# A change to a kernel

A Trainium2 kernel in raw Bass. Each change is traced through the code before it is run; then its result is given, and at the end why.

## The inputs

From the reference program:

~~~python
D_MODEL = 1024
BATCH = 1
SEQ = 256
DEPTH = 2
D_MIX = D_MODEL
GLA_WIDTH = D_MODEL // 4
N_GLA_HEADS = 4
GLA_DV = GLA_WIDTH // N_GLA_HEADS
GLA_DK = GLA_DV // 2
GLA_Q = N_GLA_HEADS * GLA_DK
GLA_V = N_GLA_HEADS * GLA_DV
GLA_RANK = 16
GATE_TEMP = 16.0
GLA_CHUNK = 64
DIFF_WIDTH = D_MODEL // 2
DIFF_DQK = 64
N_DIFF_HEADS = DIFF_WIDTH // (2 * DIFF_DQK)
DIFF_DV = 2 * DIFF_DQK
DIFF_QK = N_DIFF_HEADS * 2 * DIFF_DQK
DIFF_V = N_DIFF_HEADS * DIFF_DV
Q_BLOCK = 128
NUM_BUCKETS = 32
MAX_DISTANCE = 128
CONV_CH = D_MODEL // 4
CONV_K = 31
D_FF = 2816
PLE_DIM = 256
NORM_EPS = 1e-6
IN_SPLIT_SIZES = (GLA_Q, GLA_Q, GLA_V, GLA_V, GLA_RANK, GLA_RANK,
                  DIFF_QK, DIFF_QK, DIFF_V, CONV_CH, CONV_CH)
D_IN = GLA_Q * 2 + GLA_V * 2 + GLA_RANK * 2 + DIFF_QK * 2 + DIFF_V + CONV_CH * 2
kernel_name = "hybrid_gla_diffattn_conformer_encoder"
_drawn_inputs = setup_inputs
def setup_inputs(seed: int = 0) -> dict:
    key = jax.random.key(seed)
    ks = iter(jax.random.split(key, 40))
    def nrm(shape, scale):
        return jax.random.normal(next(ks), shape, jnp.float32) * scale
    def gain(shape):
        return 1.0 + 0.1 * jax.random.normal(next(ks), shape, jnp.float32)
    L = DEPTH
    return {
        "x": nrm((BATCH, SEQ, D_MODEL), 1.0),
        "p": nrm((DEPTH, BATCH, SEQ, PLE_DIM), 1.0),
        "ffn1_norm": gain((L, D_MODEL)),
        "ffn1_w_gate": nrm((L, D_MODEL, D_FF), D_MODEL ** -0.5),
        "ffn1_w_up": nrm((L, D_MODEL, D_FF), D_MODEL ** -0.5),
        "ffn1_w_down": nrm((L, D_FF, D_MODEL), D_FF ** -0.5),
        "mix_norm": gain((L, D_MODEL)),
        "w_in": nrm((L, D_MODEL, D_IN), D_MODEL ** -0.5),
        "w_out": nrm((L, D_MIX, D_MODEL), D_MIX ** -0.5),
        "gla_gk_up_f": nrm((L, GLA_RANK, GLA_Q), GLA_RANK ** -0.5),
        "gla_gk_bias_f": nrm((L, GLA_Q), 0.1),
        "gla_gk_up_b": nrm((L, GLA_RANK, GLA_Q), GLA_RANK ** -0.5),
        "gla_gk_bias_b": nrm((L, GLA_Q), 0.1),
        "gla_out_norm": gain((L, GLA_DV)),
        "diff_q_norm": gain((L, DIFF_DQK)),
        "diff_k_norm": gain((L, DIFF_DQK)),
        "diff_lambda": nrm((L, 4, DIFF_DQK), 0.1),
        "diff_out_norm": gain((L, DIFF_DV)),
        "rel_bias": nrm((NUM_BUCKETS, N_DIFF_HEADS, 2), 0.5),
        "conv_dw_w": nrm((L, CONV_K, CONV_CH), CONV_K ** -0.5),
        "conv_dw_b": nrm((L, CONV_CH), 0.02),
        "conv_norm_g": gain((L, CONV_CH)),
        "conv_norm_b": nrm((L, CONV_CH), 0.02),
        "ffn2_norm": gain((L, D_MODEL)),
        "ffn2_w_gate": nrm((L, D_MODEL, D_FF), D_MODEL ** -0.5),
        "ffn2_w_up": nrm((L, D_MODEL, D_FF), D_MODEL ** -0.5),
        "ffn2_w_down": nrm((L, D_FF, D_MODEL), D_FF ** -0.5),
        "ple_norm": gain((L, D_MODEL)),
        "ple_w_gate": nrm((L, D_MODEL, D_MODEL), D_MODEL ** -0.5),
        "ple_w_proj": nrm((L, PLE_DIM, D_MODEL), PLE_DIM ** -0.5),
    }
def setup_inputs(seed=0):
    import zlib
    import numpy as np
    out = dict(_drawn_inputs(seed))
    spreads = {}
    factors = {'gla_gk_bias_f': 6.095,
     'gla_gk_bias_b': 6.301,
     'conv_dw_b': 4.321,
     'conv_norm_b': 7.814,
     'ple_norm': 2.776}
    for name, (base, spread) in spreads.items():
        noise = np.random.default_rng([zlib.crc32(name.encode()), seed]).standard_normal(out[name].shape)
        drawn = base * np.exp(spread * noise) if base else spread * noise
        out[name] = __import__('jax').numpy.asarray(drawn.astype(out[name].dtype))
    for name, factor in factors.items():
        out[name] = (out[name] * factor).astype(out[name].dtype)
    return out
~~~

## The kernel

This version passes the check below. Parts that the changes do not touch are left out, as marked.

~~~python
from contextlib import ExitStack
import numpy as np
import concourse.bass as bass
from concourse import mybir
P = 128
DEPTH, SEQ, D = 2, 256, 1024
D_FF, D_IN, PLE_DIM = 2816, 2848, 256
TOKS = SEQ // P
KD = D // P
HEADS, DK, DV, CHUNK = 4, 32, 64, 64
DIFF_DQK, DIFF_DV = 64, 128
CONV_K, CONV_PAD = 31, 15
BUCKETS, MAX_DISTANCE = 32, 128
EPS = 1e-6
C_Q, C_K, C_V, C_O, C_LOW, C_DQ, C_DK, C_DV, C_CA, C_CG = 0, 128, 256, 512, 768, 800, 1312, 1824, 2336, 2592
# ... lines 16 to 20 left out
M_BM, M_RST, M_TRI, M_N = 0, 256, 768, 1280
# ... lines 22 to 38 left out
def trunk(nc, x, pt, gains, small, consts, masks, rel, w_gate, w_up, w_down, w_in, w_out, ple_gate, ple_proj, out,
# ... lines 40 to 45 left out
    at = [16512]
    def place(name, shape, dt=f32, offset=None):
        n = 4 * int(np.prod(shape[1:]))
        n += -n % 32
        if offset is None:
            offset = at[0]
            at[0] += n
        return nc.alloc_sbuf_tensor_at(name, shape, dt, offset=offset)
# ... lines 54 to 59 left out
    a1_at = at[0]
# ... lines 61 to 63 left out
    XS = place("XS", [P, TOKS, 512])
    ACC = XS
    SQ = place("SQ", [P, TOKS, 512])
    h_at = at[0]
    H = place("H", [P, 3, TOKS, 256])
    SG = place("SG", [P, TOKS, 256])
    GB = place("GB", [P, D])
    PT = place("PT", [P, 2, SEQ])
    PTS = [place(f"PT{s}", [P, 2, SEQ], f32r) for s in ("hi", "lo")]
    SM = place("SM", [P, S_N])
    CN = place("CN", [P, K_N])
    CM = place("CM", [P, M_N])
    wb_at = at[0]
    WB = place("WB", [P, 8, WIN])
    U = place("U", [P, 2, SEQ + 2 * CONV_PAD])
    STAT = place("STAT", [P, 128])
    assert at[0] <= 229344, at[0]
    PJ = place("PJ", [P, TOKS, D_IN], offset=ht_at)
    g_at = ht_at + 4 * TOKS * D_IN
    QK = place("QK", [P, 2, SEQ], offset=g_at)
    B = place("B", [P, 2, SEQ], offset=g_at + 2048)
    GA = place("GA", [P, 2, SEQ], offset=g_at + 2 * 2048)
    EP = place("EP", [P, 2, SEQ], offset=g_at + 3 * 2048)
    EN = place("EN", [P, 2, SEQ], offset=g_at + 4 * 2048)
    KET = place("KET", [P, 4, P], offset=g_at + 5 * 2048)
    LOW = place("LOW", [32, SEQ], offset=g_at + 6 * 2048)
    ST = place("ST", [P, 2, 3, 256], offset=g_at + 6 * 2048 + 1024)
    TG = place("TG", [P, 2, 256], offset=g_at + 6 * 2048 + 1024 + 6144)
    assert g_at + 6 * 2048 + 1024 + 6144 + 2048 <= ht_at + 2 * 4 * (D_FF // P) * SEQ
    VR = place("VR", [P, SEQ], offset=g_at + 4 * 2048)[:]
    AS = [place(f"AS{h}", [P, 512], offset=a0_at + 2048 * h) for h in range(4)]
    YC = place("YC", [P, 2, SEQ], offset=a0_at + 8192)
    DIAG = [place("DIAG0", [P, 2 * TAPS_PE[0], P], offset=g_at), place("DIAG1", [P, 2 * TAPS_PE[1], P], offset=a0_at + 10240)]
# ... lines 97 to 103 stand in the diff
    ident = CN[:, K_ID:K_ID + P]
    SS = STAT[:, 0:4]
    MS = STAT[:, 4:6]
    RS = STAT[:, 6:8]
    TT = STAT[:, 8:16]
    DC = STAT[:, 16:24]
    QS = STAT[:, 24:40]
    KS = STAT[:, 40:56]
    MX = STAT[:, 56:60]
    NX = STAT[:, 60:64]
    SUMS = STAT[:, 64:80]
    RC = STAT[:, 80:96]
    CF = STAT[:, 96:98]
    NLAM = STAT[:, 98:99]
    LE = STAT[:, 99:101]
    YS = STAT[:, 104:112]
    ZS = STAT[:, 112:120]
    LD = STAT[:, 120:122]
    bank = [nc.alloc_psum_tensor(f"bank{i}", [P, 512], f32) for i in range(8)]
    with ExitStack() as ctx:
        class Signal:
            def __init__(self, name, per_layer, primed=0):
                self.sem = ctx.enter_context(nc.semaphore(name))
                self.per_layer, self.primed = per_layer, primed
            def at(self, layer, n):
                return layer * self.per_layer + (self.primed + n)
        passed = {e: ctx.enter_context(nc.semaphore(f"passed_{e}")) for e in ("sp", "pool", "dve")}
        raw_ready = [Signal(f"raw_ready{i}", 32 * (UNITS // RING)) for i in range(RING)]
        hi_ready = Signal("hi_ready", UNITS)
        lo_ready = Signal("lo_ready", UNITS, RING)
        w_used = Signal("w_used", UNITS, RING)
        x_loaded = ctx.enter_context(nc.semaphore("x_loaded"))
        x_rest_loaded = ctx.enter_context(nc.semaphore("x_rest_loaded"))
# ... lines 137 to 157 left out
        silu_ready = Signal("silu_ready", 2 * 2 * CHUNKS)
        h_ready = Signal("h_ready", 2 * 2 * CHUNKS, 6)
        act_step = Signal("act_step", act_steps)
        dve_step = Signal("dve_step", dve_steps)
        proj_ready = Signal("proj_ready", 12)
        cg_tanh = Signal("cg_tanh", 2)
        conv_u = Signal("conv_u", 2)
        conv_uT = Signal("conv_uT", 1)
        conv_in = Signal("conv_in", 1)
        conv_step = Signal("conv_step", 2 * sum(TAPS_AT) + 1)
        diag_ready = Signal("diag_ready", 2)
        conv_pe = Signal("conv_pe", 1)
        ln_mean = Signal("ln_mean", 1)
        ln_centred = Signal("ln_centred", 1)
        ln_sq = Signal("ln_sq", 1)
        ln_var = Signal("ln_var", 1)
        ln_sd = Signal("ln_sd", 1)
        ln_rstd = Signal("ln_rstd", 1)
        ln_y = Signal("ln_y", 1)
        conv_tanh = Signal("conv_tanh", 1)
        conv_act = Signal("conv_act", 1)
        conv_hi = Signal("conv_hi", 1)
        conv_lo = Signal("conv_lo", 1)
        qk_T = Signal("qk_T", 1)
        qk_ready = Signal("qk_ready", 1)
        low_T = Signal("low_T", 1)
        low_ready = Signal("low_ready", 1)
        z_psum = Signal("z_psum", 1)
        z_abs = Signal("z_abs", 1)
        z_min = Signal("z_min", 1)
        z_log = Signal("z_log", 1)
        b_ready = Signal("b_ready", 1)
# ... lines 190 to 198 stand in the diff
        gla_a = Signal("gla_a", 4)
        ds_psum = Signal("ds_psum", 4)
        ds_read = Signal("ds_read", 4)
        st_ready = Signal("st_ready", 1)
        gla_o = Signal("gla_o", 2)
        gla_sq = Signal("gla_sq", 2)
        gla_ms = Signal("gla_ms", 1)
        gla_sd = Signal("gla_sd", 1)
        gla_y = Signal("gla_y", 1)
        dqk_sq = Signal("dqk_sq", 2)
        dqk_ms = Signal("dqk_ms", 2)
        dqk_sd = Signal("dqk_sd", 2)
        dqk_n = Signal("dqk_n", 2)
        dqk_T = Signal("dqk_T", 4)
        dqk_ready = Signal("dqk_ready", 4)
        lam_d = Signal("lam_d", 1)
        lam_e = Signal("lam_e", 1)
        sc_psum = Signal("sc_psum", 4)
        sc_biased = Signal("sc_biased", 4)
        p_ready = Signal("p_ready", 4)
        w_ready = Signal("w_ready", 4)
        wT_psum = Signal("wT_psum", 4)
        wT_ready = Signal("wT_ready", 4)
        o_psum = Signal("o_psum", 4)
        o_scaled = Signal("o_scaled", 1)
        o_sq = Signal("o_sq", 1)
        o_ms = Signal("o_ms", 1)
        o_sd = Signal("o_sd", 1)
        o_y = Signal("o_y", 1)
        pt_hi = Signal("pt_hi", 1)
        pt_lo = Signal("pt_lo", 1)
        pg_tanh = Signal("pg_tanh", 4)
        pg_mul = Signal("pg_mul", 4)
        wg_v = w_gate.rearrange("j l (k p) n -> (j l) p k n", p=P)
        wu_v = w_up.rearrange("j l (k p) n -> (j l) p k n", p=P)
        wd_v = w_down.rearrange("j l (k p) n -> j l p k n", p=P)
        win_v = w_in.rearrange("l (k p) n -> l p k n", p=P)
        wout_v = w_out.rearrange("l (k p) n -> l p k n", p=P)
        pg_v = ple_gate.rearrange("l (k p) n -> l p k n", p=P)
        pp_v = ple_proj.rearrange("l (k p) n -> l p k n", p=P)
        OUT_K = ((0, 1, 6, 7), (2, 3, 4, 5))
        unit_words = {}
        for f in (0, 1):
            for c in range(2 * CHUNKS):
                unit_words[U_FFN[f] + c] = 2048
            for d in range(14):
                unit_words[U_FFN[f] + 22 + d] = 512 * DOWN[d % 7]
        for g, (_, n) in enumerate(GROUPS):
# ... lines 247 to 252 stand in the diff
            return slice(512 * half, 512 * half + 512)
        def n_gu(f, c):
            return f * (CHUNKS + 2 + 8) + c
        N_DOWN = (CHUNKS, 2 * CHUNKS + 10)
        N_IN, N_OUT = CHUNKS + 2, CHUNKS + 8
        N_PG = 2 * CHUNKS + 12
        ENDS = {1: [(N_DOWN[0] + h, U_FFN[0] + 22 + 7 * h + 6) for h in (0, 1)],
                2: [(N_OUT + h, U_OUT + 2 + h) for h in (0, 1)],
                3: [(N_DOWN[1] + h, U_FFN[1] + 22 + 7 * h + 6) for h in (0, 1)],
                4: [(N_PG + h, U_PG + 2 * h + 1) for h in (0, 1)]}
        ACC_PAIR = {1: (PAIR[2], PAIR[0]), 2: (PAIR[0], PAIR[1]), 3: (PAIR[2], PAIR[1]), 4: (PAIR[1], PAIR[1])}
        PP_PAIR = (PAIR[0], PAIR[2])
        def product_done(layer, n_first, last_unit, tok):
            if tok == 0:
                return gemm_tok0.sem, gemm_tok0.at(layer, n_first + 1)
            return w_used.sem, w_used.at(layer, last_unit + 1)
        block = ctx.enter_context(nc.Block())
        @block.sync
        def _(sp):
            sp.dma_start(CN[:], consts).then_inc(const_loaded, 16)
            sp.dma_start(X[:, :, xhalf(0)], x[:, :, xhalf(0)]).then_inc(x_loaded, 16)
            layer = 0
            def load(us, i, pieces):
                sp.wait_ge(lo_ready.sem, lo_ready.at(layer, 6 * i + (us + 1 - RING)))
                sp.sem_inc(passed["sp"], 1)
                for dst, src in pieces:
                    sp.dma_start(dst, src).then_inc(raw_ready[us % RING].sem, 16)
            def slot(us, k, n):
                return raw[us % RING][:, 0:k * n].rearrange("p (k n) -> p k n", k=k)
            def chunk(cs, i, u0, row):
                n0 = 768 * i + 256 * cs
                for kh in (0, 1):
# ... lines 285 to 289 left out
            with sp.Fori(0, DEPTH) as layer:
                def ffn(f):
# ... lines 292 to 298 left out
                    for half in (0, 1):
                        k0 = 0
                        for d, n in enumerate(DOWN):
# ... lines 302 to 307 left out
                for g, (c0, n) in enumerate(GROUPS):
# ... lines 309 to 313 left out
                for kh in (0, 1):
                    for half in (0, 1):
                        u = U_OUT + 2 * kh + half
                        s = slot(u, 4, 512)
                        load(u, 0, [(s[:, 2 * j:2 * j + 2],
                                     wout_v[layer, :, OUT_K[kh][2 * j]:OUT_K[kh][2 * j] + 2, xhalf(half)])
                                    for j in (0, 1)])
                ffn(1)
                s = slot(U_PP, 2, 1024)
                load(U_PP, 0, [(s[:, j:j + 1], pp_v[layer, :, j:j + 1, :]) for j in (0, 1)])
                for half in (0, 1):
                    for kh in (0, 1):
                        u = U_PG + 2 * half + kh
                        s = slot(u, 4, 512)
                        load(u, 0, [(s[:, 2 * j:2 * j + 2], pg_v[layer, :, 4 * kh + 2 * j:4 * kh + 2 * j + 2, xhalf(half)])
                                    for j in (0, 1)])
                chunk(0, 0, UNITS, layer + 1)
            for half in (0, 1):
                for tok in (0, 1):
                    sp.wait_ge(x_half.sem, x_half.at(DEPTH - 1, 12 + 2 * half + tok + 1))
                    sp.dma_start(out[:, tok, xhalf(half)], X[:, tok, xhalf(half)]).then_inc(y_stored, 16)
            sp.wait_ge(y_stored, 64)
        @block.gpsimd
        def _(pool):
            pool.dma_start(ON[:], rel).then_inc(once_loaded, 16)
            pool.dma_start(GB[:], gains[0:1, :].partition_broadcast(P)).then_inc(gain_ready.sem, 16)
            pool.wait_ge(rt_copied, 1)
            pool.wait_ge(hi_ready.sem, 20)
            pool.dma_start(scratch.ap(), RT[:].unsqueeze(1).to_broadcast([8, P, 512])).then_inc(rel_stored, 16)
            pool.wait_ge(rel_stored, 16)
            pool.dma_start(WB[:], bass.AP(scratch, P - 1, [[511, P], [512 * P, 8], [1, WIN]])).then_inc(rel_loaded, 16)
            pool.dma_start(CM[:], masks).then_inc(masks_loaded, 16)
            with pool.Fori(0, DEPTH) as layer:
# ... lines 347 to 368 stand in the diff
                            nc.gpsimd.memset(AS[h][:], 0.0).then_inc(as_zero.sem, 1)
        @block.scalar
        def _(act):
            one, eps = CN[:, K_ONE1:K_ONE1 + 1], CN[:, K_EPS:K_EPS + 1]
            act.wait_ge(const_loaded, 16)
            act.wait_ge(rel_psum, 1)
            nc.scalar.activation(RT[:], bank[0][0:8, :], ACT.Copy).then_inc(rt_copied, 1)
            layer = 0
            chain = [0]
            def link(ins):
                chain[0] += 1
                ins.then_inc(act_step.sem, 1)
                act.wait_ge(act_step.sem, act_step.at(layer, chain[0]))
            def split(u, i=0):
                act.wait_ge(w_used.sem, w_used.at(layer, 6 * i + (u + 1 - RING)))
                act.wait_ge(raw_ready[u % RING].sem, raw_ready[u % RING].at(layer, 64 * i + 32 * (u // RING + 1)))
                n = unit_words[u]
                nc.scalar.activation(whi[u % RING][:, 0:n], raw[u % RING][:, 0:n], ACT.Copy).then_inc(hi_ready.sem, 1)
            def fill_hi(dst, n, b, gain=1.0):
                act.wait_ge(tp_full.sem, tp_full.at(layer, n + 1))
                src = bank[b][:]
                if len(dst.shape) == 3:
                    src = src.rearrange("p (k t) -> p k t", k=dst.shape[1])
                nc.scalar.activation(dst, src, ACT.Copy, scale=gain).then_inc(tp_hi.sem, 1)
            def norm_fill(q, j, A):
                half, tok = j // 2, j % 2
                fill_hi(A[0][:, 4 * half:4 * half + 4, P * tok:P * tok + P], F_NORM[q] + j, 4 + tok)
            def square(q, half, tok):
                act.wait_ge(x_half.sem, x_half.at(layer, 4 * q - 4 + (2 * half + tok + 1) if q else 0))
                if q:
                    act.wait_ge(rstd_ready.sem, rstd_ready.at(layer, q))
                if 4 * q + 2 * half + tok >= 2:
                    act.wait_ge(sq_done.sem, sq_done.at(layer, 4 * q + 2 * half + tok - 1))
# ... lines 402 to 407 left out
            with act.Fori(0, DEPTH) as layer:
# ... lines 409 to 457 left out
                def evacuate(g):
                    c0, n = GROUPS[g]
                    for tok in (0, 1):
# ... lines 461 to 463 left out
                        nc.scalar.activation(PJ[:, tok, c0:c0 + n], bank[G_PAIR[g % 2][tok]][:, 0:n], ACT.Copy,
                                             scale=RS[:, tok:tok + 1]).then_inc(proj_ready.sem, 1)
                def square_qk(i, c0):
                    for tok in (0, 1):
                        act.wait_ge(proj_ready.sem, proj_ready.at(layer, 2 * (1 + i) + tok + 1))
                        if i:
                            act.wait_ge(dqk_ms.sem, dqk_ms.at(layer, 1))
                        ins = nc.scalar.activation(SQ[:, tok, :], PJ[:, tok, c0:c0 + 512], ACT.Square)
# ... lines 472 to 503 left out
                for tok in (0, 1):
                    act.wait_ge(proj_ready.sem, proj_ready.at(layer, tok + 1))
                    nc.scalar.activation(PJ[:, tok, C_CG:C_CG + 256], PJ[:, tok, C_CG:C_CG + 256], ACT.Tanh,
# ... lines 507 to 526 left out
                for tok in (0, 1):
                    act.wait_ge(proj_ready.sem, proj_ready.at(layer, 6 + tok + 1))
                    nc.scalar.activation(TG[:, tok, :], PJ[:, tok, C_O:C_O + 256], ACT.Tanh,
# ... lines 530 to 561 left out
                nc.scalar.activation(KET[:].rearrange("p a b -> p (a b)"), bank[4][:], ACT.Copy).then_inc(ket_ready.sem, 1)
# ... lines 563 to 591 left out
                for t in (0, 1):
                    ins = nc.scalar.activation(SQ[:, t, :], PJ[:, t, C_DQ:C_DQ + 512], ACT.Square)
# ... lines 594 to 631 left out
        def _(dve):
# ... lines 633 to 650 left out
            def fill_lo(hi, lo, n, b, gain=None):
# ... lines 652 to 657 left out
                else:
                    ins = nc.vector.scalar_tensor_tensor(lo, src, gain, hi.bitcast(f32), ALU.mult, ALU.subtract)
# ... lines 660 to 664 left out
            def update(q, half, tok):
# ... lines 666 to 668 left out
                nc.vector.scalar_tensor_tensor(xv, bank[ACC_PAIR[q][half][tok]][:], 1.0 if q == 2 else 0.5, xv,
                                               ALU.mult, ALU.add).then_inc(x_half.sem, 1)
            def scaled(q, half, tok):
# ... lines 672 to 676 left out
                nc.vector.tensor_tensor(XS[:, tok, :], X[:, tok, xhalf(half)], GB[:, xhalf(half)],
                                        ALU.mult).then_inc(xs_ready.sem, 1)
# ... lines 679 to 684 left out
            with dve.Fori(0, DEPTH) as layer:
                def head(q, A, u):
# ... lines 687 to 700 left out
                    nc.vector.tensor_scalar(MS, MS, 1 / D, EPS, ALU.mult, ALU.add).then_inc(ms_ready.sem, 1)
                def head_rstd(q):
# ... lines 703 to 705 left out
                    else:
                        link(nc.vector.reciprocal(RS, MS))
                        nc.vector.tensor_scalar(RS, RS, 0.5, None, ALU.mult).then_inc(rstd_ready.sem, 1)
                def hidden(f, c, i=0):
                    for tok in (0, 1):
                        dve.wait_ge(silu_ready.sem, silu_ready.at(layer, 6 * i + (2 * (f * CHUNKS + c) + tok + 1)))
                        nc.vector.scalar_tensor_tensor(H[:, c % 3, tok, :], bank[PAIR[c % 3][tok]][:, 256:512],
                                                       RS[:, tok:tok + 1], SG[:, tok, :],
                                                       ALU.mult, ALU.mult).then_inc(h_ready.sem, 1)
# ... lines 715 to 747 left out
                def conv(n):
                    for tap in range(taps[0], taps[0] + n):
                        for ct in (0, 1):
# ... lines 751 to 753 left out
                            if tap == 0:
                                ins = nc.vector.tensor_scalar(acc, src, w, SM[:, S_CB + ct:S_CB + ct + 1], ALU.mult, ALU.add)
                            else:
                                dve.wait_ge(conv_step.sem, conv_step.at(layer, 2 * tap + ct - 1))
                                ins = nc.vector.scalar_tensor_tensor(acc, src, w, acc, ALU.mult, ALU.add)
                            ins.then_inc(conv_step.sem, 1)
                    taps[0] += n
                def ms_qk(i):
# ... lines 762 to 764 left out
                    nc.vector.tensor_scalar(S_, S_, 1 / DIFF_DQK, EPS, ALU.mult, ALU.add).then_inc(dqk_ms.sem, 1)
                def norm_qk(i, c0):
# ... lines 767 to 769 left out
                    for tok in (0, 1):
                        v = PJ[:, tok, c0:c0 + 512].rearrange("p (g d) -> p g d", d=DIFF_DQK)
                        r = S_[:, 8 * tok:8 * tok + 8].unsqueeze(2).to_broadcast([P, 8, DIFF_DQK])
                        ins = nc.vector.tensor_tensor(v, v, r, ALU.mult)
# ... lines 774 to 777 left out
                for j in (0, 1):
                    o = S_LP + 128 * j
                    ins = nc.vector.tensor_tensor_reduce(out=TG[:, j, 0:64], in0=SM[:, o:o + 64], in1=SM[:, o + 64:o + 128],
                                                         scale=1.0, scalar=0.0, op0=ALU.mult, op1=ALU.add,
                                                         accum_out=LD[:, j:j + 1])
                ins.then_inc(lam_d.sem, 1)
                nc.vector.tensor_scalar(SM[:, S_GQ:S_GQ + 1], SM[:, S_GQ:S_GQ + 1], DIFF_DQK ** -0.5, None, ALU.mult)
                nc.vector.tensor_scalar(SM[:, S_GGLA:S_GGLA + 1], SM[:, S_GGLA:S_GGLA + 1], 0.5, None, ALU.mult)
                link(nc.vector.tensor_tensor(SM[:, S_GDIFF:S_GDIFF + 1], SM[:, S_GDIFF:S_GDIFF + 1],
                                             SM[:, S_ONE_LAM:S_ONE_LAM + 1], ALU.mult))
                split(39)
                def masked(h):
                    dve.wait_ge(gla_sc.sem, gla_sc.at(layer, h + 1))
                    dve.wait_ge(as_zero.sem, as_zero.at(layer, h + 1))
                    dve.sem_inc(passed["dve"], 1)
                    nc.vector.copy_predicated(AS[h][:], CM[:, M_TRI:M_TRI + 512].bitcast(u32),
                                              bank[(2, 3, 0, 1)[h]][:]).then_inc(gla_a.sem, 1)
                def biased(h):
# ... lines 796 to 800 left out
                    dve.sem_inc(passed["dve"], 1)
# ... lines 802 to 809 left out
                    nc.vector.tensor_scalar(NX, MX, -1.0, None, ALU.mult).then_inc(sc_biased.sem, 1)
                def combine(h):
# ... lines 812 to 814 left out
                    link(nc.vector.scalar_tensor_tensor(CF, SUMS[:, 4 * h:4 * h + 2], NLAM, r[:, 2:4], ALU.mult, ALU.mult))
                    for t in (0, 1):
                        ins = nc.vector.scalar_tensor_tensor(SP[:, h % 2, t, :], SP[:, h % 2, 2 + t, :], CF[:, t:t + 1],
                                                             SP[:, h % 2, t, :], ALU.mult, ALU.add)
                    ins.then_inc(w_ready.sem, 1)
                bm = CM[:, M_BM:M_BM + 256]
                bm2 = bm.unsqueeze(1).to_broadcast([P, 2, 256])
                def b2(b):
                    return bank[b][:].rearrange("p (a e) -> p a e", a=2)
                split(40)
                for tok in (0, 1):
                    dve.wait_ge(cg_tanh.sem, cg_tanh.at(layer, tok + 1))
                    a = PJ[:, tok, C_CA:C_CA + 256]
                    nc.vector.scalar_tensor_tensor(a, PJ[:, tok, C_CG:C_CG + 256], 1.0, a, ALU.add,
                                                   ALU.mult).then_inc(conv_u.sem, 1)
# ... lines 830 to 845 left out
                for tok in (0, 1):
                    dve.wait_ge(go_tanh.sem, go_tanh.at(layer, tok + 1))
                    a = PJ[:, tok, C_O:C_O + 256]
                    ins = nc.vector.scalar_tensor_tensor(a, TG[:, tok, :], 1.0, a, ALU.add, ALU.mult)
# ... lines 850 to 858 left out
                dve.wait_ge(rel_loaded, 16)
                biased(0)
                dve.wait_ge(z_min.sem, z_min.at(layer, 1))
                dve.wait_ge(z_log.sem, z_log.at(layer, 1))
                bb, ga = B[:].rearrange("p a b -> p (a b)"), GA[:].rearrange("p a b -> p (a b)")
                link(nc.vector.tensor_tensor(ga, bb, ga, ALU.subtract))
                dve.wait_ge(masks_loaded, 16)
                link(nc.vector.tensor_tensor_scan(bb, CM[:, M_RST:M_RST + 512], ga, 0.0, ALU.mult, ALU.add))
                link(nc.vector.tensor_copy(TT, bb.rearrange("p (n c) -> p n c", c=CHUNK)[:, :, CHUNK - 1]))
                tb = TT.unsqueeze(2).to_broadcast([P, 8, CHUNK])
                b3, g3 = (v.rearrange("p (n c) -> p n c", c=CHUNK) for v in (bb, ga))
                link(nc.vector.tensor_tensor(g3[:, 4:8], g3[:, 4:8], tb[:, 4:8], ALU.add))
                link(nc.vector.tensor_tensor(b3[:, 4:8], g3[:, 4:8], b3[:, 4:8], ALU.subtract))
                nc.vector.tensor_tensor(g3, tb, b3, ALU.subtract).then_inc(b_ready.sem, 1)
                dve.wait_ge(lam_e.sem, lam_e.at(layer, 1))
                link(nc.vector.tensor_tensor(NLAM, LE[:, 1:2], LE[:, 0:1], ALU.subtract))
                link(nc.vector.tensor_tensor(NLAM, NLAM, SM[:, S_LAM:S_LAM + 1], ALU.subtract))
                combine(0)
                biased(1)
                dve.wait_ge(qk_ready.sem, qk_ready.at(layer, 1))
                dve.wait_ge(e_ready.sem, e_ready.at(layer, 1))
                q2 = QK[:, 0:1, :].to_broadcast([P, 2, SEQ])
                k2 = QK[:, 1:2, :].to_broadcast([P, 2, SEQ])
                nc.vector.tensor_tensor(GA[:], k2, GA[:], ALU.mult)
                nc.vector.scalar_tensor_tensor(EP[:], q2, DK ** -0.5, EP[:], ALU.mult, ALU.mult)
                nc.vector.tensor_tensor(EN[:], k2, EN[:], ALU.mult).then_inc(gated_ready.sem, 1)
                conv(TAPS_AT[7])
                split(48)
                combine(1)
                biased(2)
                conv(TAPS_AT[8])
                for h in range(4):
# ... lines 891 to 904 stand in the diff
                                                   ALU.mult, ALU.add)
                    nb = 3 - n
                    ins = nc.vector.scalar_tensor_tensor(ST[:, 1, 2 - dst, :], ST[:, 1, 2 - src, :],
                                                         DC[:, 4 + nb:5 + nb], ST[:, 1, 2 - dst, :], ALU.mult, ALU.add)
                    if dst == 1:
                        link(ins)
                ins.then_inc(st_ready.sem, 1)
                conv(TAPS_AT[9])
                combine(3)
                dve.wait_ge(conv_pe.sem, conv_pe.at(layer, 1))
                dve.wait_ge(conv_step.sem, conv_step.at(layer, 2 * sum(TAPS_AT)))
                nc.vector.tensor_tensor(ACC[:, 0, :], ACC[:, 0, :], bank[4][:], ALU.add).then_inc(conv_step.sem, 1)
                dve.wait_ge(ln_mean.sem, ln_mean.at(layer, 1))
                a2 = ACC[:, 0, :].rearrange("p (c t) -> p c t", c=2)
                nc.vector.tensor_tensor(a2, a2, bank[4][:, 0:SEQ].unsqueeze(1).to_broadcast([P, 2, SEQ]),
                                        ALU.subtract).then_inc(ln_centred.sem, 1)
                split(49)
                dve.wait_ge(gla_sq.sem, gla_sq.at(layer, 2))
                link(nc.vector.tensor_reduce(YS.rearrange("p (t h) -> p t h", t=2),
                                             SQ[:, 1, :].rearrange("p (t h e) -> p t h e", t=2, h=4), AX.X, ALU.add))
                nc.vector.tensor_scalar(YS, YS, 1 / DV, EPS, ALU.mult, ALU.add).then_inc(gla_ms.sem, 1)
                for t in (0, 1):
                    go = PJ[:, t, C_O:C_O + 256]
                    ins = nc.vector.tensor_tensor(PJ[:, t, 0:256], bank[2 + t][:, 0:256], go, ALU.mult)
                link(ins)
                dve.wait_ge(gla_sd.sem, gla_sd.at(layer, 1))
                link(nc.vector.reciprocal(YS, YS))
                for t in (0, 1):
                    v = PJ[:, t, 0:256].rearrange("p (h e) -> p h e", h=4)
                    ins = nc.vector.tensor_tensor(v, v, YS[:, 4 * t:4 * t + 4].unsqueeze(2).to_broadcast([P, 4, DV]), ALU.mult)
                ins.then_inc(gla_y.sem, 1)
                dve.wait_ge(ln_sd.sem, ln_sd.at(layer, 1))
                nc.vector.reciprocal(VR, VR).then_inc(ln_rstd.sem, 1)
                dve.wait_ge(ln_rstd.sem, ln_rstd.at(layer, 1))
                nc.vector.tensor_tensor(a2, a2, VR.unsqueeze(1).to_broadcast([P, 2, SEQ]),
                                        ALU.mult).then_inc(ln_y.sem, 1)
# ... lines 941 to 944 left out
                for t in (0, 1):
                    v = PJ[:, t, C_DQ:C_DQ + 512].rearrange("p (h e) -> p h e", h=4)
                    ins = nc.vector.tensor_tensor(v, bank[6 + t][:].rearrange("p (h e) -> p h e", h=4),
                                                  rc[:, :, 0, t:t + 1].to_broadcast([P, 4, DIFF_DV]), ALU.mult)
# ... lines 949 to 951 left out
                link(nc.vector.scalar_tensor_tensor(yc, ACC[:, 0, :], 1.0, yc, ALU.add, ALU.mult))
                nc.vector.tensor_scalar(yc, yc, 0.5, None, ALU.mult).then_inc(conv_act.sem, 1)
                dve.wait_ge(o_sq.sem, o_sq.at(layer, 1))
                link(nc.vector.tensor_reduce(ZS, SQ[:].rearrange("p t (h e) -> p (t h) e", e=DIFF_DV), AX.X, ALU.add))
                nc.vector.tensor_scalar(ZS, ZS, 1 / DIFF_DV, EPS, ALU.mult, ALU.add).then_inc(o_ms.sem, 1)
# ... lines 957 to 962 left out
                for t in (0, 1):
                    v = PJ[:, t, C_DQ:C_DQ + 512].rearrange("p (h e) -> p h e", h=4)
                    ins = nc.vector.tensor_tensor(v, v, ZS[:, 4 * t:4 * t + 4].unsqueeze(2).to_broadcast([P, 4, DIFF_DV]),
                                                  ALU.mult)
                ins.then_inc(o_y.sem, 1)
                split(50)
                for i, b in enumerate((5, 6)):
# ... lines 970 to 985 left out
                for half in (0, 1):
                    if half == 0:
                        split(92)
                    for tok in (0, 1):
# ... lines 990 to 992 left out
                        nc.vector.scalar_tensor_tensor(SQ[:, tok, :], SQ[:, tok, :], 1.0, bank[PP_PAIR[half][tok]][:],
                                                       ALU.add, ALU.mult).then_inc(pg_mul.sem, 1)
                        dve.wait_ge(pg_mul.sem, pg_mul.at(layer, 2 * half + tok + 1))
                        xv = X[:, tok, xhalf(half)]
                        nc.vector.scalar_tensor_tensor(xv, SQ[:, tok, :], 0.5, xv, ALU.mult, ALU.add).then_inc(x_half.sem, 1)
# ... lines 998 to 1006 left out
        def _(pe):
# ... lines 1008 to 1013 left out
            def product(out, a, k, tok, slot, j, n, n_cols, first, last, col=0):
                t = slice(P * tok, P * tok + P)
                c = slice(n * j + col, n * j + col + n_cols)
                nc.tensor.matmul(out, a[0][:, k, t], whi[slot][:, c], start=first, stop=False)
                nc.tensor.matmul(out, a[0][:, k, t], wlo[slot][:, c], start=False, stop=False)
                return nc.tensor.matmul(out, a[1][:, k, t], whi[slot][:, c], start=False, stop=last)
            def unit_tok0(u, a, ks, pair, first, last, n=512, i=0):
                pe.wait_ge(lo_ready.sem, lo_ready.at(layer, 6 * i + (u + 1)))
                for j, k in enumerate(ks):
                    ins = product(bank[pair[0]][:, 0:n], a, k, 0, u % RING, j, n, n,
                                  first and j == 0, last and j == len(ks) - 1)
                if last:
                    ins.then_inc(gemm_tok0.sem, 1)
            def unit_tok1(u, a, ks, pair, first, last, n=512):
                for j, k in enumerate(ks):
                    ins = product(bank[pair[1]][:, 0:n], a, k, 1, u % RING, j, n, n,
                                  first and j == 0, last and j == len(ks) - 1)
# ... lines 1031 to 1034 left out
            def fill(n, b, blocks, waited):
                pe.wait_ge(tp_lo.sem, tp_lo.at(layer, n - waited))
                for j, src in enumerate(blocks):
# ... lines 1038 to 1045 left out
            with pe.Fori(0, DEPTH) as layer:
# ... lines 1047 to 1052 left out
                def ffn(f):
# ... lines 1054 to 1072 left out
                    for half in (0, 1):
                        k0 = 0
                        pair = ACC_PAIR[q + 1][half]
                        for d, n in enumerate(DOWN):
# ... lines 1077 to 1090 left out
                def group(g):
# ... lines 1092 to 1098 left out
                    if g >= 2:
                        pe.wait_ge(proj_ready.sem, proj_ready.at(layer, 2 * (g - 2) + 2))
# ... lines 1101 to 1107 left out
                def transposes(b, blocks, signal, rows=P):
                    for j, src in enumerate(blocks):
                        ins = nc.tensor.transpose(bank[b][0:rows, P * j:P * j + P], src, ident)
                    ins.then_inc(signal.sem, 1)
                def proj_unit(u):
                    g, kh = (u - U_IN) // 2, (u - U_IN) % 2
                    pe.wait_ge(proj_ready.sem, proj_ready.at(layer, 2 * (g - 2) + 2))
                    n, pair = GROUPS[g][1], G_PAIR[g % 2]
                    unit(u, A0, range(4 * kh, 4 * kh + 4), pair, kh == 0, kh == 1, n)
                def diff_scores(h):
                    if h:
                        pe.wait_ge(sc_biased.sem, sc_biased.at(layer, h))
                    for t in (0, 1):
                        for m in (0, 1):
                            r = slice(64 * m, 64 * m + 64)
# ... lines 1123 to 1125 left out
                def gla_scores(h):
                    r = slice(DK * h, DK * h + DK)
                    for d in (0, 1):
                        for tok in (0, 1):
                            o = P * (2 * d + tok)
                            t = slice(P * tok, P * tok + P)
# ... lines 1132 to 1141 left out
                def values(h):
                    pe.wait_ge(wT_ready.sem, wT_ready.at(layer, h + 1))
                    for t in (0, 1):
                        for kt in (0, 1):
                            ins = nc.tensor.matmul(bank[6 + t][:, DIFF_DV * h:DIFF_DV * h + DIFF_DV],
                                                   WT[h % 2][:, P * (2 * kt + t):P * (2 * kt + t) + P],
                                                   PJ[:, kt, C_DV + DIFF_DV * h:C_DV + DIFF_DV * h + DIFF_DV],
# ... lines 1149 to 1165 left out
                transposes(6, [PJ[:, tok, C_CA + P * ct:C_CA + P * ct + P] for ct in (0, 1) for tok in (0, 1)], conv_uT)
# ... lines 1167 to 1169 left out
                for i in (0, 1):
                    transposes(4 + i, [PJ[:, tok, C_DQ + 256 * i + P * h:C_DQ + 256 * i + P * h + P]
                                       for h in (0, 1) for tok in (0, 1)], dqk_T)
                group(3)
                proj_unit(U_IN + 8)
                pe.wait_ge(dqk_n.sem, dqk_n.at(layer, 2))
                pe.wait_ge(conv_in.sem, conv_in.at(layer, 1))
                for i in (0, 1):
                    transposes(6 + i, [PJ[:, tok, C_DK + 256 * i + P * h:C_DK + 256 * i + P * h + P]
                                       for h in (0, 1) for tok in (0, 1)], dqk_T)
                pe.wait_ge(proj_ready.sem, proj_ready.at(layer, 8))
                pe.wait_ge(dqk_ready.sem, dqk_ready.at(layer, 2))
                transposes(4, [PJ[:, tok, C_LOW:C_LOW + 32] for tok in (0, 1)], low_T, 32)
                proj_unit(U_IN + 9)
                pe.wait_ge(low_ready.sem, low_ready.at(layer, 1))
                pe.wait_ge(small_ready.sem, small_ready.at(layer, 16))
                for d in (0, 1):
                    ins = nc.tensor.matmul(bank[5][:, SEQ * d:SEQ * d + SEQ], SM[0:32, S_UP + P * d:S_UP + P * d + P],
                                           LOW[:], start=True, stop=True)
                ins.then_inc(z_psum.sem, 1)
                pe.wait_ge(dqk_ready.sem, dqk_ready.at(layer, 4))
                diff_scores(0)
                proj_unit(U_IN + 10)
                pe.wait_ge(proj_ready.sem, proj_ready.at(layer, 10))
                transposes(4, [PJ[:, tok, c:c + P] for c in (C_Q, C_K) for tok in (0, 1)], qk_T)
                diff_scores(1)
                proj_unit(U_IN + 11)
                diff_scores(2)
                transpose_w(0)
                pe.wait_ge(gated_ready.sem, gated_ready.at(layer, 1))
                transposes(4, [GA[:, d, P * tok:P * tok + P] for d in (0, 1) for tok in (0, 1)], ket_T)
                for h in range(4):
                    if h == 2:
                        pe.wait_ge(proj_ready.sem, proj_ready.at(layer, 12))
# ... lines 1204 to 1215 stand in the diff
                pe.wait_ge(st_ready.sem, st_ready.at(layer, 1))
                for tok in (0, 1):
                    o = bank[2 + tok]
                    for d in (0, 1):
                        for h in range(4):
                            nc.tensor.matmul(o[:, DV * h:DV * h + DV], AS[h][:, P * (2 * d + tok):P * (2 * d + tok) + P],
                                             PJ[:, tok, C_V + DV * h:C_V + DV * h + DV],
                                             start=d == 0 and h == 0, stop=False, skip_group_check=True)
                    for par in (0, 1):
                        n = 2 * tok + par
                        r = slice(64 * par, 64 * par + 64)
                        for d, s in ((0, n - 1), (1, n)):
                            if 0 <= s <= 2:
                                ins = nc.tensor.matmul(o[r, 0:256], EP[:, d, CHUNK * n:CHUNK * n + CHUNK], ST[:, d, s, :],
                                                       start=False, stop=True, skip_group_check=True)
                    ins.then_inc(gla_o.sem, 1)
                    if tok == 0:
                        pe.wait_ge(conv_step.sem, conv_step.at(layer, 2 * sum(TAPS_AT) + 1))
                        for ct in (0, 1):
                            ins = nc.tensor.matmul(bank[4][:, 0:SEQ], ones, ACC[:, 0, SEQ * ct:SEQ * ct + SEQ],
                                                   start=ct == 0, stop=ct == 1)
                        ins.then_inc(ln_mean.sem, 1)
                pe.wait_ge(ln_sq.sem, ln_sq.at(layer, 1))
                for ct in (0, 1):
                    ins = nc.tensor.matmul(bank[4][:, SEQ:2 * SEQ], ones, SQ[:, 0, SEQ * ct:SEQ * ct + SEQ],
                                           start=ct == 0, stop=ct == 1)
                ins.then_inc(ln_var.sem, 1)
                pe.wait_ge(sc_biased.sem, sc_biased.at(layer, 4))
                values(0)
                transpose_w(2)
                values(1)
                pe.wait_ge(gla_y.sem, gla_y.at(layer, 1))
                pe.wait_ge(ln_sd.sem, ln_sd.at(layer, 1))
                fill(F_Y, 4, [PJ[:, tok, P * k:P * k + P] for k in (0, 1) for tok in (0, 1)], 0)
# ... lines 1250 to 1271 left out
                for i, b in enumerate((5, 6)):
                    fill(F_Y + 1 + i, b, [PJ[:, tok, C_DQ + P * (2 * i + h):C_DQ + P * (2 * i + h) + P]
# ... lines 1274 to 1312 left out
def kernel(x, p, ffn1_norm, ffn1_w_gate, ffn1_w_up, ffn1_w_down, mix_norm, w_in, w_out,
# ... lines 1314 to 1340 left out
    m[:, M_RST:M_RST + 512] = (np.arange(512) % CHUNK != 0)[None, :]
    same = i[:, None] // CHUNK == i[None, :] // CHUNK
# ... lines 1343 to 1372 left out
~~~

## The check

Each version is built for the chip and then run in the instruction-level simulator with its race detector on. The run must end, and the outputs must be finite and agree with the reference within bounds. A version can fail by a data race, a semaphore race, a deadlock, NaN or inf, wrong values, a read of memory that it has not written, or a refusal by the build. The simulator fills memory that was never written with NaN and refuses most reads of bytes that still belong to an earlier tile.

## Change 1, to the kernel above

~~~diff
--- before.py
+++ after.py
@@ -97,7 +97,6 @@
     assert TAPS_PE[0] <= 6 and TAPS_PE[1] <= 6 and sum(TAPS_AT) + sum(TAPS_PE) == CONV_K
     QT, KT = (place(n, [P, 4, SEQ], offset=a1_at + 8192 * i) for i, n in enumerate(("QT", "KT")))
     WT = [place(f"WT{i}", [P, 512], offset=a1_at + 8192 * i + 4096) for i in (0, 1)]
-    V2 = [place(f"V2_{t}", [P, 2, 256], offset=a1_at + 8192 * t + 6144) for t in (0, 1)]
     SP = place("SP", [P, 2, 4, SEQ], offset=h_at)
     ON = place("ON", [BUCKETS, I_N], offset=wb_at)
     RT = place("RT", [8, 512], offset=wb_at + 4096)
@@ -190,9 +189,7 @@
         e_ready = Signal("e_ready", 1)
         gated_ready = Signal("gated_ready", 1)
         go_tanh = Signal("go_tanh", 2)
-        v2_zero = Signal("v2_zero", 1)
         as_zero = Signal("as_zero", 4)
-        v2_ready = Signal("v2_ready", 1)
         ket_T = Signal("ket_T", 1)
         ket_ready = Signal("ket_ready", 1)
         gla_sc = Signal("gla_sc", 4)
@@ -247,6 +244,7 @@
             unit_words[U_IN + 2 * g] = unit_words[U_IN + 2 * g + 1] = 4 * n
         for u in (*range(U_OUT, U_OUT + 4), *range(U_PP, UNITS + 2)):
             unit_words[u] = 2048
+        STATES = [((0, 0), (0, 2)), ((1, 2),), ((0, 1), (1, 1)), ((1, 3),)]
         PAIR = [(0, 1), (2, 3), (6, 7)]
         G_PAIR = [PAIR[1], PAIR[0]]
         def xhalf(half):
@@ -347,22 +345,10 @@
                 pool.wait_ge(x_half.sem, x_half.at(layer, 0))
                 pool.dma_start(SM[:], small[layer]).then_inc(small_ready.sem, 16)
                 pool.dma_start(PT[:], pt[layer]).then_inc(pt_ready.sem, 16)
-                for t in (0, 1):
-                    last = nc.gpsimd.memset(V2[t][:], 0.0)
-                last.then_inc(v2_zero.sem, 1)
                 for q in (1, 2, 3, 4):
                     pool.wait_ge(xs_ready.sem, xs_ready.at(layer, 4 * q))
                     pool.dma_start(GB[:], gains[bass.ds(4 * layer + q, 1), :].partition_broadcast(P)).then_inc(gain_ready.sem, 16)
                     if q == 1:
-                        pool.wait_ge(proj_ready.sem, proj_ready.at(layer, 10))
-                        pool.wait_ge(v2_zero.sem, v2_zero.at(layer, 1))
-                        pool.sem_inc(passed["pool"], 1)
-                        for t in (0, 1):
-                            for par in (0, 1):
-                                r = slice(64 * par, 64 * par + 64)
-                                last = nc.gpsimd.tensor_copy(V2[t][r, par, :], PJ[r, t, C_V:C_V + 256])
-                        last.then_inc(v2_ready.sem, 1)
-                        pool.wait_ge(v2_ready.sem, v2_ready.at(layer, 1))
                         pool.wait_ge(w_used.sem, w_used.at(layer, U_OUT))
                         pool.sem_inc(passed["pool"], 1)
                         for h in range(4):
@@ -891,14 +877,15 @@
                     masked(h)
                 biased(3)
                 combine(2)
-                dve.wait_ge(ds_psum.sem, ds_psum.at(layer, 1))
-                nc.vector.tensor_tensor(ST[:, 0, 0:2, :], b2(2), bm2, ALU.mult).then_inc(ds_read.sem, 1)
-                dve.wait_ge(ds_psum.sem, ds_psum.at(layer, 2))
-                nc.vector.tensor_tensor(ST[:, 0, 2, :], bank[3][:, 0:256], bm, ALU.mult).then_inc(ds_read.sem, 1)
-                dve.wait_ge(ds_psum.sem, ds_psum.at(layer, 3))
-                nc.vector.tensor_tensor(ST[:, 1, 0, :], bank[0][:, 256:512], bm, ALU.mult).then_inc(ds_read.sem, 1)
-                dve.wait_ge(ds_psum.sem, ds_psum.at(layer, 4))
-                nc.vector.tensor_tensor(ST[:, 1, 1:3, :], b2(1), bm2, ALU.mult).then_inc(ds_read.sem, 1)
+                st = ST[:].rearrange("p d s e -> p (d s) e")
+                for i, b in enumerate((2, 3, 0, 1)):
+                    dve.wait_ge(ds_psum.sem, ds_psum.at(layer, i + 1))
+                    slots = [3 * d + n - d for d, n in STATES[i]]
+                    if len(slots) == 2:
+                        ins = nc.vector.tensor_tensor(st[:, slots[0]:slots[1] + 1:slots[1] - slots[0], :], b2(b), bm2, ALU.mult)
+                    else:
+                        ins = nc.vector.tensor_tensor(st[:, slots[0], :], bank[b][:, 0:256], bm, ALU.mult)
+                    ins.then_inc(ds_read.sem, 1)
                 dve.wait_ge(ds_read.sem, ds_read.at(layer, 4))
                 for dst, src, n in ((1, 0, 1), (2, 1, 2)):
                     nc.vector.scalar_tensor_tensor(ST[:, 0, dst, :], ST[:, 0, src, :], DC[:, n:n + 1], ST[:, 0, dst, :],
@@ -1204,12 +1191,14 @@
                     gla_scores(h)
                 transpose_w(1)
                 diff_scores(3)
-                pe.wait_ge(v2_ready.sem, v2_ready.at(layer, 1))
                 pe.wait_ge(ket_ready.sem, ket_ready.at(layer, 1))
-                for i in range(4):
+                for i, b in enumerate((2, 3, 0, 1)):
                     pe.wait_ge(gla_a.sem, gla_a.at(layer, i + 1))
-                    nc.tensor.matmul(bank[(2, 3, 0, 1)[i]][:], KET[:, i, :], V2[i % 2][:].rearrange("p a b -> p (a b)"),
-                                     start=True, stop=True).then_inc(ds_psum.sem, 1)
+                    for j, (d, n) in enumerate(STATES[i]):
+                        tok, r = n // 2, slice(CHUNK * (n % 2), CHUNK * (n % 2) + CHUNK)
+                        ins = nc.tensor.matmul(bank[b][:, 256 * j:256 * j + 256], KET[r, 2 * d + tok, :],
+                                               PJ[r, tok, C_V:C_V + 256], start=True, stop=True)
+                    ins.then_inc(ds_psum.sem, 1)
                 conv_taps(0)
                 conv_taps(1)
                 ones = CN[:, K_ONE:K_ONE + P]
~~~

### Trace

1. The diff, in order.
- Allocation: `V2` (two [P,2,256] tiles at `a1_at + 8192*t + 6144`) goes away.
- Signals: `v2_zero` and `v2_ready` go away.
- `STATES` is added: four tuples of (direction, chunk).
- Pool: the memsets of `V2`, the waits on `proj_ready` 10 and `v2_zero`, one `sem_inc(passed["pool"], 1)`, the copies, and the wait on `v2_ready` go away.
- DVE: the four masked evacuations of banks 2, 3, 0, 1 into `ST` become a loop with computed slots.
- PE: the wait on `v2_ready` goes away; four K=128 matmuls become six K=64 matmuls reading `KET[r, ...]` and `PJ[r, tok, C_V:...]`.

2. Which state goes where? The old matmul i used `KET[:, i, :]` with i = 2d + tok and `V2[i % 2]`, whose half par holds only rows of chunk parity par. Bank i thus held, in columns 256*par, the state of direction d, chunk 2*tok + par.
- i=0: (d0,n0),(d0,n1) to `ST[:,0,0:2]`.
- i=1: (d0,n2) from bank 3 columns 0:256 to `ST[:,0,2]`.
- i=2: (d1,n1) from bank 0 columns 256:512 to `ST[:,1,0]`.
- i=3: (d1,n2),(d1,n3) to `ST[:,1,1:3]`.
So slot = 3d + n - d, that is n for d=0 and 3 + n - 1 for d=1.

3. The new slots by hand.
- i=0: (0,0),(0,2) gives slots 0, 2; the slice `0:3:2` selects 0 and 2.
- i=1: (1,2) gives 3+2-1 = 4.
- i=2: (0,1),(1,1) gives 1 and 3; the slice `1:4:2` selects 1 and 3.
- i=3: (1,3) gives 5.
All six slots 0 to 5 are written once, with ST[0,0..2] = n 0,1,2 and ST[1,0..2] = n 1,2,3. The state map is the same. Column halves j match `b2(b)[:, j]`, and single states use columns 0:256. `b2` gives [P,2,256], `bm2` is [P,2,256], and the destination is [P,2,256].

4. Do the new matmuls compute the same sum? `r` is rows 64*(n%2) to +64; `tok = n // 2`. For (0,2): tok=1, r=0:64, `KET[0:64, 1, :]`, `PJ[0:64, 1, 256:512]`. For (1,1): tok=0, r=64:128, `KET[64:128, 2, :]`. For (1,3): tok=1, r=64:128, `KET[64:128,3,:]`. The removed rows were zero in `V2`, so the sum is unchanged. Output is [128, 256] fp32: KET's free size 128 is M and N is 256.

5. Are the operands legal? Both operands start on the same partition, 0 or 64, with 64 rows. The Trainium skill puts row tiles at 0/32/64/96 and requires the tile position to match the operands' start partitions. `diff_scores` already slices 64*m rows. `PJ` is placed fp32, as is `KET`, and `values` already feeds `PJ` to a matmul.

6. Does a bank receive writes from two different row tiles? The PSUM page says that different row tiles may not access one bank at the same time and that software must order them; measured, this raises a collision, and matmuls in different row groups run concurrently. So the row groups per bank matter.
- Bank 2: (0,0) r=0:64, (0,2) r=0:64: same row tile.
- Bank 3: (1,2) r=0:64 alone.
- Bank 0: (0,1) r=64:128, (1,1) r=64:128: same row tile.
- Bank 1: (1,3) r=64:128 alone.
`STATES` groups by chunk parity, so each bank sees one row tile. Consecutive banks differ, so bank 3 to bank 0 is a row switch across different banks.

7. What about earlier PE writes to those banks, from other row tiles? `gla_scores(h)` writes bank (2,3,0,1)[h] from rows 32h. Before the matmuls on bank i, PE waits `gla_a` i+1, which DVE increments in `masked(i)` after reading that bank and after waiting `gla_sc` h+1. Those writes have thus finished. Later writers of banks 2 and 3, the outputs `o`, come after `st_ready`, which follows `ds_read` 4.

8. Does the second `start=True` in a bank harm the first half? The skill says that `first_mm` clears the bank's bits, not data, and a matmul with it overwrites its own columns. Each half is a single-matmul group with start and stop both true, so nothing accumulates afterwards and columns 0:256 keep their data. `transposes` packs blocks into one bank in the same non-accumulating way. The later `o` groups begin with start at d=0,h=0.

9. Is one increment enough for both halves? `ins.then_inc(ds_psum.sem, 1)` sits on the second matmul; the tensor page says that MATMULs complete in program order, so it covers the first. Four increments per layer agree with `Signal("ds_psum", 4)`, and DVE's `ds_read` receives four.

10. Who writes `PJ[..., C_V:C_V+256]` before the PE reads it? ACT `evacuate` writes it with `proj_ready`. The Pool waited for 10. PE itself runs `pe.wait_ge(proj_ready.sem, proj_ready.at(layer, 10))` before the qk transposes, and at h == 2 waits for 12, the total. Both precede the new matmuls in PE order, so every projection group has landed. `C_V` is 256:512; later DVE writes `PJ[:, t, 0:256]` after `gla_sq` 2, which does not overlap `C_V`. Overwrites by the next layer's or the FFN's use of that region come after the later `o` matmuls, which also read `C_V` and already needed that protection.

11. Is `KET` ready? `pe.wait_ge(ket_ready...)` stays. It is written by ACT in one instruction.

12. What did the Pool's removed waits carry? After them the Pool waits `w_used` at `U_OUT` before the `AS` memsets, which comes after all input projection units' use. `AS` lies at a0_at, over A0, which `w_used` guards. Was the dropped `proj_ready` 10 wait needed there? The memset waits for the PE consumption of every unit below `U_OUT`, a later point than group evacuation 10. `masked` waits `as_zero` h+1, as before.
Another order: could the PE's path to `w_used` U_OUT depend on the Pool? Unit U_IN+11 runs before `gla_scores`, with no dependence on the memsets.

13. Is the removed `sem_inc(passed["pool"], 1)` counted elsewhere? Every visible use of `passed` is an increment after a wait, with no visible wait on it; it is a bare semaphore without a per-layer count. Lines at the end are left out, but a clear there would not count increments.

14. Does another left-out line read `v2_zero`, `v2_ready` or `V2`? The memory at a1_at + 6144 lay in A1; the Pool's memset needed its ordering against A1, and dropping a writer removes a hazard. `WT` at +4096 spans 2048 bytes to +6144, untouched. No printed line still names them.

15. Do the strided DVE writes race with the following combination? It waits `ds_read` 4, so all four writes completed on DVE. The first chain step reads slots 0 and 1 in d=0, and 5 and 4 in d=1, all covered. Slot 3 is likewise covered. `ST` sits beside `TG` with no size change, and its previous-layer readers are unaltered.
PE writes bank 3 while DVE reads bank 2: different banks. For bank 2, DVE waits `ds_psum` 1, after both halves.

16. Forecast: the riskiest new access is the pair of half-row matmuls writing one bank; the parity grouping in `STATES` keeps each bank on one row tile, and `gla_a` i+1 closes the earlier users. `PJ` is covered by `proj_ready` 12. No printed fault remains, so a pass is expected.

Verdict before the run: it passes the check (chance of passing: 88 in 100).

### Result

The version passed the check.

## Why change 1 passed

A near version failed with a data race:

~~~text
PsumBankConflict: PSUM bank conflict (core 0): PE WRITE(bank2) and the earlier PE WRITE(bank2) both use PSUM bank 2, partitions 0-31, and nothing orders them: the earlier instruction is PE instruction #1231 and engine PE is only synchronized with PE instructions through #1210. PSUM collision: two Tensor Engine matmuls from different row tiles (stationary operands at SBUF partitions 0 and 64, tiling mode 64x128) write the same PSUM bank quadrant (partitions 0-127 and 0-127) without ordering. The PE array runs different row tiles of one tiling mode concurrently; on trn2 this is NRT error 1004 (PSUM_COLLISION) at 4 or more fp32 columns per matmul and silently wrong sums at 1-2 columns.
[cut]
~~~

From that version to this one:

~~~diff
--- before.py
+++ after.py
@@ -245,4 +245,5 @@
         for u in (*range(U_OUT, U_OUT + 4), *range(U_PP, UNITS + 2)):
             unit_words[u] = 2048
+        STATES = [((0, 0), (0, 2)), ((1, 2),), ((0, 1), (1, 1)), ((1, 3),)]
         PAIR = [(0, 1), (2, 3), (6, 7)]
         G_PAIR = [PAIR[1], PAIR[0]]
@@ -877,12 +878,13 @@
                 biased(3)
                 combine(2)
-                dve.wait_ge(ds_psum.sem, ds_psum.at(layer, 1))
-                nc.vector.tensor_tensor(ST[:, 0, 0:2, :], b2(2), bm2, ALU.mult).then_inc(ds_read.sem, 1)
-                dve.wait_ge(ds_psum.sem, ds_psum.at(layer, 2))
-                nc.vector.tensor_tensor(ST[:, 0, 2, :], bank[3][:, 0:256], bm, ALU.mult).then_inc(ds_read.sem, 1)
-                dve.wait_ge(ds_psum.sem, ds_psum.at(layer, 3))
-                nc.vector.tensor_tensor(ST[:, 1, 0, :], bank[0][:, 256:512], bm, ALU.mult).then_inc(ds_read.sem, 1)
-                dve.wait_ge(ds_psum.sem, ds_psum.at(layer, 4))
-                nc.vector.tensor_tensor(ST[:, 1, 1:3, :], b2(1), bm2, ALU.mult).then_inc(ds_read.sem, 1)
+                st = ST[:].rearrange("p d s e -> p (d s) e")
+                for i, b in enumerate((2, 3, 0, 1)):
+                    dve.wait_ge(ds_psum.sem, ds_psum.at(layer, i + 1))
+                    slots = [3 * d + n - d for d, n in STATES[i]]
+                    if len(slots) == 2:
+                        ins = nc.vector.tensor_tensor(st[:, slots[0]:slots[1] + 1:slots[1] - slots[0], :], b2(b), bm2, ALU.mult)
+                    else:
+                        ins = nc.vector.tensor_tensor(st[:, slots[0], :], bank[b][:, 0:256], bm, ALU.mult)
+                    ins.then_inc(ds_read.sem, 1)
                 dve.wait_ge(ds_read.sem, ds_read.at(layer, 4))
                 for dst, src, n in ((1, 0, 1), (2, 1, 2)):
@@ -1191,10 +1193,10 @@
                 diff_scores(3)
                 pe.wait_ge(ket_ready.sem, ket_ready.at(layer, 1))
-                for i in range(4):
+                for i, b in enumerate((2, 3, 0, 1)):
                     pe.wait_ge(gla_a.sem, gla_a.at(layer, i + 1))
-                    for par in ((0, 1), (0,), (1,), (0, 1))[i]:
-                        r = slice(CHUNK * par, CHUNK * par + CHUNK)
-                        ins = nc.tensor.matmul(bank[(2, 3, 0, 1)[i]][:, 256 * par:256 * par + 256], KET[r, i, :],
-                                               PJ[r, i % 2, C_V:C_V + 256], start=True, stop=True)
+                    for j, (d, n) in enumerate(STATES[i]):
+                        tok, r = n // 2, slice(CHUNK * (n % 2), CHUNK * (n % 2) + CHUNK)
+                        ins = nc.tensor.matmul(bank[b][:, 256 * j:256 * j + 256], KET[r, 2 * d + tok, :],
+                                               PJ[r, tok, C_V:C_V + 256], start=True, stop=True)
                     ins.then_inc(ds_psum.sem, 1)
                 conv_taps(0)
~~~

The place most likely to break is the pair of half-height matmuls that share a PSUM bank. Each contracts 64 rows, so `KET[r, 2 * d + tok, :]` starts at partition 0 or 64 and selects one of two row tiles. The Trainium skill's PSUM page leaves it to software to order two row tiles that write one bank, since PE queue order does not.

`STATES = [((0, 0), (0, 2)), ((1, 2),), ((0, 1), (1, 1)), ((1, 3),)]` groups the six states by `n % 2`. Banks 2 and 3 receive only rows 0:64, banks 0 and 1 only rows 64:128.

The near version looped `for par in ((0, 1), (0,), (1,), (0, 1))[i]` with `r = slice(CHUNK * par, CHUNK * par + CHUNK)`. At i = 0 it wrote both halves of bank 2, from partitions 0 and 64, with no wait between. The message names that bank, those start partitions and tiling mode 64x128. At i = 3 bank 1 had the same pattern; the message, printed only in part, does not name it.

Regrouping moves states between banks, so the DVE evacuation had to follow: `slots = [3 * d + n - d for d, n in STATES[i]]` gives 0 and 2, 4, 1 and 3, 5, filling every `ST` slot once. Earlier readers of each bank are closed by `gla_a.at(layer, i + 1)`.

On a chip. No chip run of this version is shown, and a pass in the simulator leaves that open.

The trace in hindsight. The forecast was right. Step 6 decided it: it asked whether one bank meets two row tiles and showed that the parity grouping prevents this. Step 3's slots 0 and 2, 4, 1 and 3, 5 recount correctly. Step 13's "Every visible use of `passed` is an increment after a wait" holds in `load`, in `masked` and before the Pool's `AS` memsets; in `biased` the lines before the increment are left out, and the step's conclusion about a reset rests on left-out lines too. Step 14 also rests on left-out lines for other uses of the removed names; the clean run settles that none breaks the build.

To carry over. When a full-height matmul is split into partial-row matmuls, list the stationary operand's start partition for every write to each PSUM bank: two different row tiles of one tiling mode in one PSUM bank quadrant need an ordering beyond PE queue order.
